# A change to a kernel

A Trainium2 kernel in Tile. Each change is traced through the code before it is run; then its result is given, and at the end why.

## The inputs

From the reference program:

~~~python
D_MODEL = 1024
BATCH = 1
SEQ = 1024
DEPTH = 2
CHUNK = 64
N_META = 16
N_PAD = CHUNK - N_META
N_MIXERS = 2
RMS_EPS = 1e-6
L2_EPS = 1e-6
GDN_QK_HEADS = 8
GDN_V_HEADS = 16
GDN_HEAD_DIM = 128
GDN_CONV = 4
GDN_KEY_DIM = GDN_QK_HEADS * GDN_HEAD_DIM
GDN_VAL_DIM = GDN_V_HEADS * GDN_HEAD_DIM
GDN_QKV_DIM = 2 * GDN_KEY_DIM + GDN_VAL_DIM
GDN_IN = GDN_QKV_DIM + GDN_VAL_DIM + 2 * GDN_V_HEADS
ML_HEADS = 4
ML_QK_DIM = 128
ML_V_DIM = 256
ML_GATE_CAP = 15.0
ML_QK_TOT = ML_HEADS * ML_QK_DIM
ML_V_TOT = ML_HEADS * ML_V_DIM
ML_IN = 2 * ML_QK_TOT + 2 * ML_V_TOT + 2 * ML_HEADS
FFN_DIM = 2816
FFN_CONV = 3
N_GDN_LAYERS = (DEPTH + 1) // 2
N_ML_LAYERS = DEPTH // 2
kernel_name = "hybrid_gdn_mlstm_convffn_trunk"
_drawn_inputs = setup_inputs
def setup_inputs(seed: int = 0) -> dict:
    key = jax.random.key(seed)
    ks = jax.random.split(key, 20)
    f32 = jnp.float32
    nrm = lambda k, shape, s: jax.random.normal(k, shape, f32) * s
    x = nrm(ks[0], (BATCH, SEQ, D_MODEL), 1.0)
    meta_tokens = nrm(ks[1], (N_META, D_MODEL), 1.0)
    norm_w = 1.0 + nrm(ks[2], (DEPTH, 4, D_MODEL), 0.05)
    gdn_w_in = nrm(ks[3], (N_GDN_LAYERS, D_MODEL, GDN_IN), D_MODEL ** -0.5)
    gdn_conv_w = nrm(ks[4], (N_GDN_LAYERS, GDN_CONV, GDN_QKV_DIM), GDN_CONV ** -0.5)
    gdn_a_log = jnp.log(jax.random.uniform(ks[5], (N_GDN_LAYERS, GDN_V_HEADS), f32, 1.0, 16.0))
    dt = jnp.exp(jax.random.uniform(ks[6], (N_GDN_LAYERS, GDN_V_HEADS), f32, np.log(1e-3), np.log(1e-1)))
    gdn_dt_bias = dt + jnp.log(-jnp.expm1(-dt))
    gdn_norm_w = 1.0 + nrm(ks[7], (N_GDN_LAYERS, GDN_HEAD_DIM), 0.05)
    gdn_w_out = nrm(ks[8], (N_GDN_LAYERS, GDN_VAL_DIM, D_MODEL), GDN_VAL_DIM ** -0.5)
    ml_w_in = nrm(ks[9], (N_ML_LAYERS, D_MODEL, ML_IN), D_MODEL ** -0.5)
    ig_b = nrm(ks[10], (N_ML_LAYERS, ML_HEADS), 0.1)
    fg_b = jnp.linspace(3.0, 6.0, ML_HEADS, dtype=f32)[None] + nrm(ks[11], (N_ML_LAYERS, ML_HEADS), 0.1)
    ml_gate_b = jnp.concatenate([ig_b, fg_b], -1)
    ml_norm_w = 1.0 + nrm(ks[12], (N_ML_LAYERS, ML_V_TOT), 0.05)
    ml_w_out = nrm(ks[13], (N_ML_LAYERS, ML_V_TOT, D_MODEL), ML_V_TOT ** -0.5)
    ffn_w_up = nrm(ks[14], (DEPTH, D_MODEL, 2 * FFN_DIM), D_MODEL ** -0.5)
    ffn_conv_w = nrm(ks[15], (DEPTH, FFN_CONV, 2 * FFN_DIM), FFN_CONV ** -0.5)
    ffn_conv_b = nrm(ks[16], (DEPTH, 2 * FFN_DIM), 0.01)
    ffn_w_down = nrm(ks[17], (DEPTH, FFN_DIM, D_MODEL), FFN_DIM ** -0.5)
    return {"x": x, "meta_tokens": meta_tokens, "norm_w": norm_w,
            "gdn_w_in": gdn_w_in, "gdn_conv_w": gdn_conv_w, "gdn_a_log": gdn_a_log,
            "gdn_dt_bias": gdn_dt_bias, "gdn_norm_w": gdn_norm_w, "gdn_w_out": gdn_w_out,
            "ml_w_in": ml_w_in, "ml_gate_b": ml_gate_b, "ml_norm_w": ml_norm_w, "ml_w_out": ml_w_out,
            "ffn_w_up": ffn_w_up, "ffn_conv_w": ffn_conv_w, "ffn_conv_b": ffn_conv_b, "ffn_w_down": ffn_w_down}
def setup_inputs(seed=0):
    import zlib
    import numpy as np
    out = dict(_drawn_inputs(seed))
    spreads = {}
    factors = {'ffn_conv_b': 4.202}
    for name, (base, spread) in spreads.items():
        noise = np.random.default_rng([zlib.crc32(name.encode()), seed]).standard_normal(out[name].shape)
        drawn = base * np.exp(spread * noise) if base else spread * noise
        out[name] = __import__('jax').numpy.asarray(drawn.astype(out[name].dtype))
    for name, factor in factors.items():
        out[name] = (out[name] * factor).astype(out[name].dtype)
    return out
~~~

## The kernel

This version passes the check below. Parts that the changes do not touch are left out, as marked.

~~~python
from itertools import islice
import numpy as np
import concourse.bass as bass
import concourse.tile as tile
from concourse import mybir
from concourse.masks import make_identity
F32 = mybir.dt.float32
F32R = mybir.dt.float32r
F16 = mybir.dt.float16
AF = mybir.ActivationFunctionType
ALU = mybir.AluOpType
PSUM = bass.MemoryType.PSUM
DRAM = bass.MemoryType.DRAM
P = 128
D = 1024
KD = D // P
SEQ = 1024
NMETA = 16
NTOK = NMETA + SEQ
BS = 348
NB = 3
TP = NB * BS
CH = 116
NC_B = BS // CH
NCH = TP // CH
NQK = 8
NV = 16
GDN_COLS = 6176
GDN_T = 48
ML_H = 4
ML_T = 24
FFN = 2816
NF = FFN // P
EPS = 1e-6
LEVELS = (2, 4, 8, 16, 32, 64)
def weave(*parts):
    live = [[g, max(n, 1), 0] for g, n in parts]
    while live:
        p = min(live, key=lambda p: (p[2] + 0.5) / p[1])
        try:
            next(p[0])
            p[2] += 1
        except StopIteration:
            live.remove(p)
def run(g):
    for _ in g:
        pass
class Trunk:
    def __init__(self, tc, a):
        self.tc, self.nc, self.a = tc, tc.nc, a
    def page(self, tag, name, bufs, dt=F32):
        return self.pool.tile([P, BS], dt, tag=tag, name=name, bufs=bufs)
    def split_weights(self, src, name, km=None, cols=P):
        nc = self.nc
        n = km[0] * km[1] if km else KD
        hi = self.pw.tile([P, KD, P], F32R, tag="whi", name=f"whi_{name}")[:, :, :cols]
        lo = self.pw.tile([P, KD, P], F32R, tag="wlo", name=f"wlo_{name}")[:, :, :cols]
        half = n // 2
        for i in range(2):
            sl = slice(i * half, (i + 1) * half)
            raw = self.pw.tile([P, KD // 2, P], F32, tag="raw", name=f"raw_{name}_{i}", bufs=2)[:, :half, :cols]
            if km:
                kh = km[0] // 2
                nc.sync.dma_start(raw.rearrange("p (k m) c -> p k m c", k=kh), src[:, i * kh : (i + 1) * kh])
            else:
                nc.sync.dma_start(raw, src[:, sl])
            nc.scalar.copy(hi[:, sl], raw)
            nc.gpsimd.tensor_tensor(lo[:, sl], raw, hi[:, sl].bitcast(F32), ALU.subtract)
        return hi, lo
    def split_act(self, src, hi, lo, lo_engine=None):
        nc = self.nc
        nc.scalar.copy(hi, src)
        (lo_engine or nc.vector).tensor_tensor(lo, src, hi.bitcast(F32), ALU.subtract)
    def mm3(self, out, w, x, k0, start, stop):
        nc = self.nc
        nc.tensor.matmul(out, w[0], x[0], start=start, stop=False)
        nc.tensor.matmul(out, w[0], x[1], start=False, stop=False)
        nc.tensor.matmul(out, w[1], x[0], start=False, stop=stop)
    def project(self, w, b, name, rows=P):
        ps = self.ps.tile([P, 512], F32, tag="pj", name=f"pj_{name}_{b}", bufs=2)
        for k in range(KD):
            self.mm3(ps[:rows, :BS], (w[0][:, k, :], w[1][:, k, :]), self.x[b][k], k, k == 0, k == KD - 1)
        return ps[:rows, :BS]
    def rstd(self, ps, scale, eps, name, tag="rs", bufs=2):
        nc = self.nc
        t = self.page(tag, f"rs_{name}", bufs)
        nc.scalar.activation(t, ps, AF.Ln, bias=self.const(eps), scale=scale)
        nc.scalar.activation(t, t, AF.Exp, scale=-0.5)
        return t
    def const(self, v):
        return self.consts[v]
    def scratch(self, name):
        return self.page("ast", name, 3)
    def feature_sum(self, pages, name):
        nc = self.nc
        ps = self.ps.tile([P, 512], F32, tag="sp", name=f"fs_{name}", bufs=2)
        for m in range(0, len(pages), 2):
            sq = [self.scratch(f"sq_{name}_{m + i}") for i in range(2)]
            for i in range(2):
                nc.scalar.activation(sq[i], pages[m + i], AF.Square)
            nc.gpsimd.tensor_tensor(sq[0], sq[0], sq[1], ALU.add)
            nc.tensor.matmul(ps[:, :BS], self.ones, sq[0], start=m == 0, stop=m + 2 == len(pages))
        return ps[:, :BS]
    def pre_norm(self, hs, b, row, name):
        nc = self.nc
        out = []
        for m in range(KD):
            hi = self.page("A", f"xh_{name}_{b}_{m}", 48, F32R)
            lo = self.page("A", f"xl_{name}_{b}_{m}", 48, F32R)
            w = self.nw[:, row, m : m + 1]
            nc.scalar.activation(hi, hs[m], AF.Copy, scale=w)
            nc.vector.scalar_tensor_tensor(lo, hs[m], w, hi.bitcast(F32), ALU.mult, ALU.subtract)
            out.append((hi, lo))
        return out, self.rstd(self.feature_sum(hs, f"{name}{b}"), 1.0 / D, EPS, f"{name}{b}", "rx", 3)
    def boundary(self, mix, b, post, pre, name):
        nc = self.nc
        hs = []
        for m in range(KD):
            h = self.fp.tile([P, BS], F32, tag="hs", name=f"hs_{name}_{b}_{m}", bufs=KD)
            nc.sync.dma_start(h, self.hs_src[b][m])
            hs.append(h)
        r = self.rstd(self.feature_sum(mix, f"o{name}{b}"), 1.0 / D, EPS, f"o{name}{b}")
        last = pre is None
        new_src = []
        for m in range(KD):
            nc.vector.scalar_tensor_tensor(mix[m], mix[m], self.nw[:, post, m : m + 1], r, ALU.mult, ALU.mult)
            (nc.vector if m % 2 else nc.gpsimd).tensor_tensor(hs[m], hs[m], mix[m], ALU.add)
            if last:
                t0 = max(NMETA - b * BS, 0)
                t1 = min(NTOK - b * BS, BS)
                o0 = b * BS + t0 - NMETA
                nc.sync.dma_start(self.a["out"][m * P : (m + 1) * P, o0 : o0 + t1 - t0], hs[m][:, t0:t1])
            else:
                d = self.pd.tile([P, BS], F32, tag=f"hs_{name}_{b}_{m}", name=f"hsd_{name}_{b}_{m}", bufs=1)
                nc.sync.dma_start(d, hs[m])
                new_src.append(d)
        if last:
            return None
        self.new_src.append(new_src)
        return self.pre_norm(hs, b, pre, name)
    def out_group(self, g, ks, last, w, inputs, acc, name, post, pre, tag):
        nc = self.nc
        n = len(ks)
        def slab(mp):
            t = self.split_weights(
                w[ks[0] : ks[0] + n, :, 2 * mp : 2 * mp + 2, :].rearrange("k p m c -> p k m c"), f"{name}{g}_{mp}", (n, 2)
            )
            return t
        def unit(b, m, t):
            ps = self.ps.tile([P, 512], F32, tag="pj", name=f"op_{name}_{g}_{b}_{m}", bufs=2)
            for i, k in enumerate(ks):
                self.mm3(ps[:, :BS], (t[0][:, 2 * i + m % 2, :], t[1][:, 2 * i + m % 2, :]), inputs(k, b), i, i == 0, i == n - 1)
            if g == 0:
                acc[b][m] = self.page(tag, f"acc_{name}_{b}_{m}", self.bufs[tag])
                nc.vector.tensor_copy(acc[b][m], ps[:, :BS])
            else:
                with self.tc.high_priority(3000 if last else 0):
                    nc.vector.tensor_tensor(acc[b][m], acc[b][m], ps[:, :BS], ALU.add)
        slabs = [slab(mp) for mp in range(KD // 2)]
        if last:
            self.new_src, nxt = [], []
            ins = nc.scalar.preload_act_table_set("natural_log_exp_and_others")
            self.order(ins, self.last_act)
        for b in range(NB):
            for m in range(KD):
                unit(b, m, slabs[m // 2])
                yield
            if last:
                nxt.append(self.boundary(acc[b], b, post, pre, name))
        if last:
            self.hs_src = self.new_src
            self.x, self.r = zip(*nxt) if pre is not None else (None, None)
    def gate_rows(self, w, b, name):
        row = self.core.tile([P, BS], F32, tag="e", name=f"grow_{name}_{b}", bufs=3)[:32]
        self.nc.vector.tensor_tensor(row, self.project(w, b, f"g{name}", rows=32), self.r[b][:32], ALU.mult)
        return row
    def gates_columns(self, rows, name):
        nc = self.nc
        cols = self.core.tile([CH, BS], F32, tag="att", name=f"gcol_{name}", bufs=4)[:, : NCH * 32]
        pt = self.ps.tile([P, 512], F32, tag="sp", name=f"gt_{name}", bufs=2)
        for c in range(NCH):
            row = rows[c // NC_B][:, c % NC_B * CH : (c % NC_B + 1) * CH]
            nc.tensor.transpose(pt[:CH, c * 32 : (c + 1) * 32], row, self.ident[:32, :32])
        nc.vector.tensor_copy(cols, pt[:CH, : NCH * 32])
        return cols.rearrange("p (c g) -> p c g", g=32)
    def pair(self, n, name, tag="att"):
        t = self.core.tile([CH, BS], F32, tag=tag, name=name, bufs=4)
        return t[:, :n], t[:, n : 2 * n]
    def log1p_exp_neg_abs(self, x, u, z, z2, p):
        nc = self.nc
        nc.scalar.activation(u, x, AF.Abs)
        nc.scalar.activation(u, u, AF.Exp, scale=-1.0)
        nc.vector.tensor_scalar(z, u, 2.0, None, ALU.add)
        nc.vector.reciprocal(z, z)
# ... lines 195 to 202 left out
    def decay_tables(self, g, li, n, name):
        nc = self.nc
        w = n * NCH
        mk = lambda s, p=CH: self.tp.tile([p, n, NCH], F32, tag=f"dt_{s}", name=f"dt_{s}_{name}", bufs=1)
        f = lambda t: t.rearrange("p h c -> p (h c)")
        pg = self.ps.tile([P, 512], F32, tag="sp", name=f"cum_{name}", bufs=2)
        nc.tensor.matmul(pg[:CH, :w], self.tri, g, start=True, stop=True)
        G, s1, nE, kt, gt = mk("G"), mk("s1"), mk("nE"), mk("kt"), mk("gt", P)
        nc.vector.tensor_copy(f(G), pg[:CH, :w])
        pl = self.ps.tile([P, 512], F32, tag="sp", name=f"tot_{name}", bufs=2)
        nc.tensor.matmul(pl[:, :w], self.ones[:CH, :], g, start=True, stop=True)
        nc.scalar.activation(f(gt), pl[:, :w], AF.Exp)
        nc.vector.tensor_tensor(f(s1), li, f(G), ALU.subtract)
        nc.vector.tensor_tensor(f(kt), pl[:CH, :w], f(s1), ALU.add)
        nc.scalar.activation(f(kt), f(kt), AF.Exp)
# ... lines 218 to 220 left out
    def decay_block(self, tb, li, h, b, name, rows_bias=None):
        nc = self.nc
        pr = self.ps.tile([P, 512], F32, tag="sp", name=f"row_{name}", bufs=2)
# ... lines 224 to 226 left out
        eG = self.core.tile([P, BS], F32, tag="e", name=f"eG_{name}", bufs=3)
        nc.scalar.activation(eG, pr[:, :BS], AF.Exp)
        E = self.core.tile([CH, BS], F32, tag="e", name=f"E_{name}", bufs=3)
# ... lines 230 to 235 left out
    def score_block(self, lhs, rhs, mask, name):
        nc = self.nc
        ps = self.ps.tile([P, 512], F32, tag="sp", name=f"sc_{name}", bufs=2)
        for c in range(NC_B):
            sl = slice(c * CH, (c + 1) * CH)
            nc.tensor.matmul(ps[:CH, sl], lhs[:, sl], rhs[:, sl], start=True, stop=True)
        out = self.core.tile([CH, BS], F32, tag=f"sc_{name[:2]}", name=f"scs_{name}", bufs=1)
        v = lambda t: t.rearrange("p (c i) -> p c i", c=NC_B)
        nc.vector.tensor_tensor(v(out), v(ps[:CH, :BS]), mask.unsqueeze(1).broadcast_to([CH, NC_B, CH]), ALU.mult)
        return out
    def gdn_gates(self, rows):
        nc = self.nc
        cols = self.gates_columns(rows, "gdn")
        w = NV * NCH
        hc = lambda t: t.rearrange("p (h c) -> p h c", c=NCH)
        swap = lambda lo: cols[:, :, lo : lo + NV].rearrange("p c h -> p h c")
        bx, ax = self.pair(w, "gd_x")
        u, z = self.pair(w, "gd_u")
        z2, p = self.pair(w, "gd_p")
        g, _ = self.pair(w, "gd_g", "qd")
        lb = self.tp.tile([CH, NV, NCH], F32, tag="lb", name="gd_lb", bufs=1)
# ... lines 257 to 259 left out
        lbf = lb.rearrange("p h c -> p (h c)")
        nc.vector.scalar_tensor_tensor(lbf, bx, 0.0, p, ALU.min, ALU.subtract)
        self.log1p_exp_neg_abs(ax, u, z, z2, p)
        nc.vector.scalar_tensor_tensor(g, ax, 0.0, p, ALU.max, ALU.add)
        nc.vector.tensor_tensor(hc(g), hc(g), self.nea.unsqueeze(2).broadcast_to([CH, NV, NCH]), ALU.mult)
        return lb, self.decay_tables(g, lbf, NV, "gdn")
    def gdn(self):
# ... lines 267 to 271 left out
        tiles = lambda h: [h, NQK + h, 2 * NQK + 2 * h, 2 * NQK + 2 * h + 1, 32 + 2 * h, 32 + 2 * h + 1]
        def project(n):
            h, part = divmod(n, NB)
            if part < 2:
                if h + 1 < NQK:
                    t = tiles(h + 1)
                    yield from self.gdn_project(h + 1, t[2 * part : 2 * part + 2], 2 * part)
                    if part == 1:
                        self.burst([y for i in range(4) for y in self.pages_of[h + 1, i]], self.last, AF.Silu)
            elif h + 1 < NQK:
                yield from self.gdn_project(h + 1, tiles(h + 1)[4:], 4)
                self.burst([y for i in (4, 5) for y in self.pages_of[h + 1, i]], self.last, AF.Silu)
        wg = self.split_weights(a["gdn_gate_w"], "gdn_gates", None, 32)
        t0 = tiles(0)
        ws = [self.split_weights(a["gdn_w_in"][t], f"gi{t}") for t in t0[:3]]
        rows = []
        for b in range(NB):
            rows.append(self.gate_rows(wg, b, "gdn"))
            for i in range(3):
                self.gdn_unit(0, i, t0[i], ws[i], b)
        lb, tb = self.gdn_gates(rows)
        run(self.gdn_project(0, t0[3:4], 3))
        self.burst([y for i in range(4) for y in self.pages_of[0, i]], self.last, AF.Silu)
        def first():
            yield from self.gdn_project(0, tiles(0)[4:], 4)
            self.burst([y for i in (4, 5) for y in self.pages_of[0, i]], self.last, AF.Silu)
        weave((self.gdn_prepare(0, tb, lb), 13), (first(), 6))
        out = self.gdn_out([0, 1, 2])
        for n in range(n_all):
            parts = [(self.gdn_recur(n, tb), 15)]
            if n + 1 < n_all:
                parts.insert(0, (self.gdn_prepare(n + 1, tb, lb), 13))
            if n:
                parts.append((self.gdn_finish(n - 1), 2))
            parts.append((project(n), 6) if n < n_all - NB else (islice(out, 16), 16))
            weave(*parts)
        weave((self.gdn_finish(n_all - 1), 2), (out, 24))
    def conv(self, pool, ps, y, taps, bias, key, b, name, bufs):
        nc = self.nc
        K = taps.shape[1]
        u = pool.tile([P, K - 1 + BS], F32, tag="u", name=f"u_{name}", bufs=bufs)
        nc.vector.tensor_tensor(u[:, K - 1 :], ps, self.r[b], ALU.mult)
        old = self.tails.pop(key, None)
        if old is None:
            nc.gpsimd.memset(u[:, : K - 1], 0.0)
        else:
            nc.gpsimd.tensor_copy(u[:, : K - 1], old)
        if b < NB - 1:
            tail = pool.tile([P, K - 1], F32, tag="tail", name=f"tail_{name}", bufs=6)
            nc.gpsimd.tensor_copy(tail, u[:, BS:])
            self.tails[key] = tail
        nc.scalar.activation(y, u[:, K - 1 :], AF.Identity, scale=taps[:, K - 1 : K], bias=0.0 if bias is None else bias)
        for j in range(K - 2, -1, -1):
            ins = nc.vector.scalar_tensor_tensor(y, u[:, j : j + BS], taps[:, j : j + 1], y, ALU.mult, ALU.add)
        return ins
    def gdn_unit(self, h, i, t, w, b):
        nc = self.nc
        ps = self.project(w, b, f"gi{t}")
        y = self.page("C", f"gy_{t}_{b}", self.c_pages)
        self.pages_of.setdefault((h, i), []).append(y)
        if i >= 4:
            self.last = nc.vector.tensor_tensor(y, ps, self.r[b], ALU.mult)
        else:
            self.last = self.conv(self.core, ps, y, self.cw[:, t, :], None, t, b, f"g{t}_{b}", 2)
    def gdn_project(self, h, tiles, i0):
        for i, t in enumerate(tiles):
            w = self.split_weights(self.a["gdn_w_in"][t], f"gi{t}")
            for b in range(NB):
                self.gdn_unit(h, i0 + i, t, w, b)
                yield
    def burst(self, pages, after, func):
        tc, nc = self.tc, self.nc
        with tc.high_priority(100000):
            prev = after
            for y in pages:
                ins = nc.scalar.activation(y, y, func)
                self.order(ins, prev)
                prev = ins
            self.last_act = nc.scalar.preload_act_table_set("natural_log_exp_and_others")
            self.order(self.last_act, prev)
    def order(self, later, earlier):
        self.tc.add_manual_dep(
            later.ins,
            earlier.ins.name,
            mybir.DependencyInfo(mybir.DependencyClass.NoSync, mybir.DependencyReason.DATA),
            reason="issue order",
        )
    def gdn_prepare(self, n, tb, lb):
# ... lines 360 to 362 left out
        nm = f"{h}_{b}"
        ksq = self.scratch(f"ksq_{nm}")
        nc.scalar.activation(ksq, k, AF.Square)
        ps = self.ps.tile([P, 512], F32, tag="sp", name=f"kn_{nm}", bufs=2)
        nc.tensor.matmul(ps[:, :BS], self.ones, ksq, start=True, stop=True)
        rk = self.rstd(ps[:, :BS], 1.0, EPS, f"k{nm}")
        nc.vector.tensor_tensor(k, k, rk, ALU.mult)
        yield
# ... lines 371 to 374 left out
        at, qd, invs = [], [], []
        XT = [None, None]
        for i in range(2):
            vh = 2 * h + i
            E, eG = self.decay_block(tb, lb, vh, b, f"{vh}_{b}")
            invs.append(self.inverse(kk, E, f"{vh}_{b}", i, XT))
            next(invs[i])
            att = core.tile([CH, BS], F32, tag="att", name=f"att_{vh}_{b}", bufs=4)
            nc.gpsimd.tensor_tensor(att, qk, E, ALU.mult)
            at.append(att)
            qe = core.tile([P, BS], F32, tag="qd", name=f"qd_{vh}_{b}", bufs=4)
            nc.gpsimd.tensor_tensor(qe, q, eG, ALU.mult)
            qd.append(qe)
            yield
        while invs:
# ... lines 390 to 394 left out
    def gdn_recur(self, n, tb):
# ... lines 396 to 398 left out
        at, qd, XT = self.blocks[n]
# ... lines 400 to 403 left out
        def turn(c):
            cc = b * NC_B + c
            sl = slice(c * CH, (c + 1) * CH)
            kts[c] = core.tile([CH, 2, P], F32, tag="ktb", name=f"ktb_{nm}_{c}", bufs=2)
            vts[c] = core.tile([CH, 2, P], F32, tag="vt", name=f"vt_{nm}_{c}", bufs=2)
            pt = self.ps.tile([P, 512], F32, tag="sp", name=f"tr_{nm}_{c}", bufs=2)
            for i, t in enumerate((k, v0, v1)):
                nc.tensor.transpose(pt[:CH, i * P : (i + 1) * P], t[:, sl], self.ident)
            nc.scalar.copy(vts[c], pt[:CH, P : 3 * P].rearrange("p (i d) -> p i d", i=2))
            nc.vector.tensor_tensor(
                kts[c],
                pt[:CH, :P].unsqueeze(1).broadcast_to([CH, 2, P]),
                tb["kt"][:, 2 * h : 2 * h + 2, cc : cc + 1].broadcast_to([CH, 2, P]),
                ALU.mult,
            )
        o = core.tile([P, 2, BS], F32, tag="o", name=f"o_{nm}", bufs=2)
        def outputs(c, S, wv):
            sl = slice(c * CH, (c + 1) * CH)
            po = self.ps.tile([P, 512], F32, tag="sp", name=f"oc_{nm}_{c}", bufs=2)
            for i in range(2):
                os = po[:, i * CH : (i + 1) * CH]
                if S is not None:
                    nc.tensor.matmul(os, S[:, i, :], qd[i][:, sl], start=True, stop=False)
                nc.tensor.matmul(os, wv[:, i, :], at[i][:, sl], start=S is None, stop=True)
            nc.scalar.copy(o[:, :, sl], po[:, : 2 * CH].rearrange("p (i t) -> p i t", i=2))
        waiting = None
        turn(0); turn(1)
        yield
        for c in range(NC_B):
            S = self.S
            cc = b * NC_B + c
            sl = slice(c * CH, (c + 1) * CH)
            cn = f"{nm}_{c}"
            if S is None:
                r = [vts[c][:, i, :] for i in range(2)]
            else:
                ps = self.ps.tile([P, 512], F32, tag="sp", name=f"ks_{cn}", bufs=2)
                nc.tensor.matmul(ps[:CH, : 2 * P], k[:, sl], S.rearrange("p i d -> p (i d)"), start=True, stop=True)
                r = []
                for i in range(2):
                    rt = core.tile([CH, P], F32, tag=f"r{i}", name=f"r{i}_{cn}", bufs=1)
                    nc.vector.scalar_tensor_tensor(
                        rt, ps[:CH, i * P : (i + 1) * P], tb["nE"][:, 2 * h + i, cc : cc + 1], vts[c][:, i, :], ALU.mult, ALU.add
                    )
                    r.append(rt)
                yield
            pw = self.ps.tile([P, 512], F32, tag="sp", name=f"w_{cn}", bufs=2)
            for i in range(2):
                nc.tensor.matmul(pw[:CH, i * P : (i + 1) * P], XT[i][:, sl], r[i], start=True, stop=True)
            wv = core.tile([CH, 2, P], F32, tag="wv", name=f"wv_{cn}", bufs=2)
            nc.vector.tensor_copy(wv.rearrange("p i d -> p (i d)"), pw[:CH, : 2 * P])
            if c + 2 < NC_B:
                turn(c + 2)
            yield
            if cc < NCH - 1:
                pn = self.ps.tile([P, 512], F32, tag="sp", name=f"S_{cn}", bufs=2)
                for i in range(2):
                    nc.tensor.matmul(pn[:, i * P : (i + 1) * P], kts[c][:, i, :], wv[:, i, :], start=True, stop=True)
                Sn = core.tile([P, 2, P], F32, tag="S", name=f"St_{cn}", bufs=2)
                if S is None:
                    nc.vector.tensor_copy(Sn.rearrange("p i d -> p (i d)"), pn[:, : 2 * P])
                else:
                    for i in range(2):
                        nc.vector.scalar_tensor_tensor(
                            Sn[:, i, :], S[:, i, :], tb["gt"][:, 2 * h + i, cc : cc + 1], pn[:, i * P : (i + 1) * P], ALU.mult, ALU.add
# ... lines 469 to 477 left out
        qsq = core.tile([P, BS], F32, tag="qsq", name=f"qsq_{nm}", bufs=1)
        nc.scalar.activation(qsq, q, AF.Square, scale=float(np.sqrt(P * EPS * P)))
        self.blocks[n] = (o, qsq)
    def gdn_finish(self, n):
        h, b = divmod(n, NB)
        o, qsq = self.blocks.pop(n)
        for i in range(2):
            vh = 2 * h + i
            z = self.pages_of[h, 4 + i][b]
            self.finish_head([o[:, i, :]], [z], [self.gnw], qsq, vh, b, 1.28e-10, f"{vh}_{b}")
            yield
    def finish_head(self, os, zs, ws, extra, k0, b, eps, name):
# ... lines 490 to 492 left out
        for i, o in enumerate(os):
            sq = self.scratch(f"osq_{name}_{i}")
            nc.scalar.activation(sq, o, AF.Square)
            if acc is not None:
                nc.gpsimd.tensor_tensor(sq, sq, acc, ALU.add)
            acc = sq
        ps = self.ps.tile([P, 512], F32, tag="sp", name=f"on_{name}", bufs=2)
        nc.tensor.matmul(ps[:, :BS], self.ones, acc, start=True, stop=True)
        r = self.rstd(ps[:, :BS], 1.0 / (n * P), eps, f"on{name}")
        for i, o in enumerate(os):
            nc.vector.scalar_tensor_tensor(o, o, ws[i], r, ALU.mult, ALU.mult)
            y = self.scratch(f"gy_{name}_{i}")
            nc.gpsimd.tensor_tensor(y, o, zs[i], ALU.mult)
            d = self.pd.tile([P, BS], F32, tag=f"o_{self.sub}_{k0 + i}_{b}", name=f"od_{self.sub}_{k0 + i}_{b}", bufs=1)
            nc.sync.dma_start(d, y)
            self.o_src[k0 + i, b] = d
    def inverse(self, kk, E, name, par, out):
# ... lines 510 to 512 left out
        half = lambda tag, n, dt=F16: core.tile([CH, NC_B, CH], dt, tag=tag, name=f"{tag}_{name}", bufs=n)
# ... lines 514 to 516 left out
        A = core.tile([CH, BS], F32, tag="e", name=f"A_{name}", bufs=3)
        nc.gpsimd.tensor_tensor(A, kk, E, ALU.mult)
        nc.gpsimd.tensor_tensor(al, v3(A), ah, ALU.subtract)
        yield
        I, Ib = self.i16, self.i16.unsqueeze(1).broadcast_to([CH, NC_B, CH])
        X, Z = half("X", 2), half("Z", 2)
        bank = lambda tag, n: self.ps.tile([P, 512], F32, tag=tag, name=f"{tag}_{name}_{n}", bufs=2)[:CH]
# ... lines 524 to 573 left out
        R = half("l0", 2)
# ... lines 575 to 580 left out
        XT = core.tile([CH, BS], F32, tag="XT", name=f"XT_{name}", bufs=4)
        nc.scalar.copy(XT, pf[:, :BS])
        out[par] = XT
    def ml_gates(self, rows):
        nc = self.nc
        cols = self.gates_columns(rows, "ml")
        w = ML_H * NCH
        hc = lambda t: t.rearrange("p (h c) -> p h c", c=NCH)
        li = self.tp.tile([CH, ML_H, NCH], F32, tag="li", name="mg_li", bufs=1)
# ... lines 590 to 592 left out
        p, _ = self.pair(w, "mg_p")
        for t, lo in ((lif, 0), (lf, ML_H)):
            src = cols[:, :, lo : lo + ML_H].rearrange("p c h -> p h c")
            nc.vector.tensor_tensor(hc(t), src, self.mgb[:, lo : lo + ML_H].unsqueeze(2).broadcast_to([CH, ML_H, NCH]), ALU.add)
            nc.scalar.activation(t, t, AF.Tanh, scale=1.0 / 15.0)
            nc.vector.tensor_scalar(t, t, 15.0, None, ALU.mult)
        self.log1p_exp_neg_abs(lf, u, z, z2, p)
        nc.vector.scalar_tensor_tensor(lf, lf, 0.0, p, ALU.min, ALU.subtract)
        return li, self.decay_tables(lf, lif, ML_H, "ml")
    def mlstm(self):
# ... lines 603 to 606 left out
        tiles = lambda h: [h, ML_H + h, 8 + 2 * h, 9 + 2 * h, 16 + 2 * h, 17 + 2 * h]
        def project(n):
            h, part = divmod(n, NB)
            if h + 1 < ML_H:
                yield from self.ml_project(h + 1, tiles(h + 1)[2 * part : 2 * part + 2], 2 * part)
                if part == 2:
                    self.burst([y for i in (4, 5) for y in self.pages_of[h + 1, i]], self.last, AF.Sigmoid)
        def first():
            yield from self.ml_project(0, t0[4:], 4)
            self.burst([y for i in (4, 5) for y in self.pages_of[0, i]], self.last, AF.Sigmoid)
        wg = self.split_weights(a["ml_gate_w"], "ml_gates", None, 32)
        t0 = tiles(0)
        ws = [self.split_weights(a["ml_w_in"][t], f"mi{t}") for t in t0[:3]]
        rows = []
        for b in range(NB):
            rows.append(self.gate_rows(wg, b, "ml"))
            for i in range(3):
                self.ml_unit(0, i, t0[i], ws[i], b)
        li, tb = self.ml_gates(rows)
        run(self.ml_project(0, t0[3:4], 3))
        n_all = ML_H * NB
        weave((self.ml_prepare(0, tb, li), 4), (first(), 6))
        out = self.ml_out([0])
        for n in range(n_all):
            parts = [(self.ml_recur(n, tb), 9), (project(n), 6) if n < n_all - NB else (islice(out, 8), 8)]
            if n + 1 < n_all:
                parts.insert(0, (self.ml_prepare(n + 1, tb, li), 4))
            if n:
                parts.append((self.ml_finish(n - 1), 1))
            weave(*parts)
        weave((self.ml_finish(n_all - 1), 1), (out, 1))
    def ml_unit(self, h, i, t, w, b):
        nc = self.nc
        ps = self.project(w, b, f"mi{t}")
        y = self.page("C", f"my_{t}_{b}", self.c_pages)
        self.pages_of.setdefault((h, i), []).append(y)
        if i == 0:
            self.last = nc.vector.scalar_tensor_tensor(y, ps, float(P) ** -0.5, self.r[b], ALU.mult, ALU.mult)
        else:
            self.last = nc.vector.tensor_tensor(y, ps, self.r[b], ALU.mult)
    def ml_project(self, h, tiles, i0):
        for i, t in enumerate(tiles):
            w = self.split_weights(self.a["ml_w_in"][t], f"mi{t}")
            for b in range(NB):
                self.ml_unit(h, i0 + i, t, w, b)
                yield
    def ml_prepare(self, n, tb, li):
        nc, core = self.nc, self.core
        h, b = divmod(n, NB)
        q, k = self.pages_of[h, 0][b], self.pages_of[h, 1][b]
        nm = f"{h}_{b}"
        qk = self.score_block(k, q, self.m_incl, f"mq{nm}")
        yield
        E, eG = self.decay_block(tb, li, h, b, f"m{nm}")
        at = core.tile([CH, BS], F32, tag="att", name=f"matt_{nm}", bufs=4)
        nc.gpsimd.tensor_tensor(at, qk, E, ALU.mult)
        qd = core.tile([P, BS], F32, tag="qd", name=f"mqd_{nm}", bufs=4)
        nc.gpsimd.tensor_tensor(qd, q, eG, ALU.mult)
        yield
        self.blocks[n] = (at, qd)
    def ml_recur(self, n, tb):
# ... lines 668 to 670 left out
        at, qd = self.blocks[n]
# ... lines 672 to 674 left out
        ktb = core.tile([CH, NC_B, P], F32, tag="ktb", name=f"mktb_{nm}", bufs=2)
        vt = core.tile([CH, NC_B, 3, P], F32, tag="vt", name=f"mvt_{nm}", bufs=2)
        nc.gpsimd.memset(vt[:, :, 2, :], 1.0)
        for c in range(NC_B):
            cc = b * NC_B + c
            sl = slice(c * CH, (c + 1) * CH)
            pt = self.ps.tile([P, 512], F32, tag="px", name=f"mtr_{nm}_{c}", bufs=2)
            for i, t in enumerate((k, v0, v1)):
                nc.tensor.transpose(pt[:CH, i * P : (i + 1) * P], t[:, sl], self.ident)
            nc.scalar.copy(vt[:, c, :2, :], pt[:CH, P : 3 * P].rearrange("p (i d) -> p i d", i=2))
            nc.vector.tensor_scalar(ktb[:, c, :], pt[:CH, :P], tb["kt"][:, h, cc : cc + 1], None, ALU.mult)
            yield
        o = core.tile([P, 3, BS], F32, tag="o", name=f"mo_{nm}", bufs=2)
        fl = lambda t: t.rearrange("p i d -> p (i d)")
        for c in range(NC_B):
            S = self.S
# ... lines 691 to 693 left out
            po = self.ps.tile([P, 512], F32, tag="pp", name=f"moc_{cn}", bufs=2)
            for i in range(3):
                os = po[:, i * CH : (i + 1) * CH]
                if S is not None:
                    nc.tensor.matmul(os, S[:, i, :], qd[:, sl], start=True, stop=False)
                nc.tensor.matmul(os, vt[:, c, i, :], at[:, sl], start=S is None, stop=True)
            nc.scalar.copy(o[:, :, sl], po[:, : 3 * CH].rearrange("p (i t) -> p i t", i=3))
            yield
            if cc < NCH - 1:
                pn = self.ps.tile([P, 512], F32, tag="pp", name=f"mS_{cn}", bufs=2)
                nc.tensor.matmul(pn[:, : 3 * P], ktb[:, c, :], fl(vt[:, c, :, :]), start=True, stop=True)
                Sn = core.tile([P, 3, P], F32, tag="S", name=f"mSt_{cn}", bufs=2)
                if S is None:
                    nc.vector.tensor_copy(fl(Sn), pn[:, : 3 * P])
                else:
                    nc.vector.scalar_tensor_tensor(fl(Sn), fl(S), tb["gt"][:, h, cc : cc + 1], pn[:, : 3 * P], ALU.mult, ALU.add)
                self.S = Sn
# ... lines 711 to 726 left out
    def gdn_out(self, groups):
        return self.mixer_out(groups, NV, self.a["gdn_w_out"], "go", 1, 2)
    def ml_out(self, groups):
        return self.mixer_out(groups, 2 * ML_H, self.a["ml_w_out"], "mo", 5, 6)
    def mixer_out(self, groups, nk, w_out, name, post, pre):
        nc = self.nc
        if groups[0] == 0:
# ... lines 734 to 746 left out
    def ffn(self, L, post, pre):
# ... lines 748 to 750 left out
        def unit(j, half, w, b):
            t = half * NF + j
            ps = self.project(w, b, f"fu{L}_{t}")
            y = self.fp.tile([P, BS], F32, tag="fy", name=f"fy_{L}_{t}_{b}", bufs=5)
# ... lines 755 to 764 left out
        weights = lambda j, half: self.split_weights(a["ffn_w_up"][L, half * NF + j], f"fu{L}_{half * NF + j}")
# ... lines 766 to 781 left out
        for g, ks in enumerate(groups):
            make(ks)
            run(self.out_group(g, ks, g == len(groups) - 1, a["ffn_w_down"][L], lambda k, b: mids[k, b], acc, f"f{L}", post, pre, "C"))
    def ffn_constants(self, L):
        self.fcw = self.fp.tile([P, 2 * NF, 3], F32, name=f"fcw_{L}")
        self.fcb = self.fp.tile([P, 2 * NF], F32, name=f"fcb_{L}")
        self.nc.sync.dma_start(self.fcw, self.a["ffn_conv_w"][:, L])
        self.nc.sync.dma_start(self.fcb, self.a["ffn_conv_b"][:, L])
    def page_m(self, name, dt=F32):
        return self.fp.tile([P, BS], dt, tag="M", name=name, bufs=25)
    def run(self, ctx):
        tc, nc, a = self.tc, self.nc, self.a
        self.c_pages = 24
        self.bufs = dict(A=48, C=self.c_pages)
        self.pool = ctx.enter_context(tc.tile_pool(name="pages", bufs=1))
        self.pw = ctx.enter_context(tc.tile_pool(name="weights", bufs=4))
        self.pc = ctx.enter_context(tc.tile_pool(name="constants", bufs=1))
        self.pd = ctx.enter_context(tc.tile_pool(name="spill", bufs=1, space=DRAM))
        self.ps = ctx.enter_context(tc.tile_pool(name="psum", bufs=1, space=PSUM))
        pc = self.pc
        ld = lambda n, shape, dt=F32: self._load(n, shape, dt)
        self.ident = pc.tile([P, P], F32, name="ident")
        make_identity(nc, self.ident)
        self.ones = pc.tile([P, P], F32, name="ones")
        nc.vector.memset(self.ones, 1.0)
        self.i16 = pc.tile([CH, CH], F16, name="i16")
        nc.vector.tensor_copy(self.i16, self.ident[:CH, :CH])
        self.tri = ld("tri", [CH, CH])
        self.m_incl = ld("tri", [CH, CH], name="m_incl") if False else self.tri
        self.m_strict = ld("m_strict", [CH, CH])
        self.m0 = ld("m0", [CH, CH], F16)
        mw = a["mlev"].shape[1]
        ml = ld("mlev", [CH, mw], F16)
        self.mlev, o = [], 0
        for s in LEVELS:
            n = {2: 58, 4: 56, 8: 56, 16: 64, 32: 64, 64: 64}[s]
            self.mlev.append(ml[:, o : o + n])
            o += n
        self.nw = ld("norm_w", [P, 8, KD])
# ... lines 821 to 828 left out
        self.consts = {}
        vals = (EPS, 1.28e-10)
        ct = pc.tile([P, len(vals)], F32, name="cvals")
        for i, v in enumerate(vals):
            nc.vector.memset(ct[:, i : i + 1], v)
            self.consts[v] = ct[:, i : i + 1]
        self.hs_src = [[a["hs0"][b, m] for m in range(KD)] for b in range(NB)]
        def phase(name, bufs=1):
            return tc.tile_pool(name=name, bufs=bufs, reuse_waits="tile")
        first = []
        self.tails = {}
        for b in range(NB):
            hs = []
            for m in range(KD):
                h = self.page("C", f"hs_in_{b}_{m}", self.c_pages)
                nc.sync.dma_start(h, self.hs_src[b][m])
                hs.append(h)
            first.append(self.pre_norm(hs, b, 0, "in"))
        self.x, self.r = zip(*first)
        with phase("gdn_tables") as self.tp, phase("gdn_core") as self.core:
            self.plev = []
            for s in LEVELS:
                t = self.core.tile([CH, NC_B, CH], F16, tag=f"pl{s}", name=f"pl{s}", bufs=1)
                nc.gpsimd.memset(t, 0.0)
                self.plev.append(t)
            self.sub = "g"
            self.gdn()
        with phase("ffn0") as self.fp:
            self.ffn_constants(0)
            run(self.gdn_out([3]))
# ... lines 859 to 866 left out
    def _load(self, n, shape, dt=F32, name=None):
        t = self.pc.tile(shape, dt, name=name or f"c_{n}")
        self.nc.sync.dma_start(t, self.a[n])
        return t
def constants():
# ... lines 872 to 879 left out
    for s in LEVELS:
        rows = np.arange(CH)[:, None]
        n = {2: 58, 4: 56, 8: 56, 16: 64, 32: 64, 64: 64}[s]
        cols = np.arange(CH + 64)
        cols = cols[(cols // s) % 2 == 0][:n][None, :]
        parts.append(((rows // (2 * s) == cols // (2 * s)) & ((rows // s) % 2 == 1)).astype(np.float16))
    c["mlev"] = np.concatenate(parts, 1)
    return c
def arrange(x, meta_tokens, norm_w, gdn_w_in, gdn_conv_w, gdn_a_log, gdn_dt_bias, gdn_norm_w, gdn_w_out, ml_w_in, ml_gate_b, ml_norm_w, ml_w_out, ffn_w_up, ffn_conv_w, ffn_conv_b, ffn_w_down):
    f = lambda t: np.ascontiguousarray(t)
    hs = np.concatenate([meta_tokens, x[0], np.zeros((TP - NTOK, D), x.dtype)], 0)
    o = {}
    o["hs0"] = f(hs.reshape(NB, BS, KD, P).transpose(0, 2, 3, 1))
    cols = lambda w, n: f(w[:, : n * P].reshape(KD, P, n, P).transpose(2, 1, 0, 3))
    rows = lambda w: f(w.reshape(-1, P, KD, P))
    pad32 = lambda w: f(np.concatenate([w, np.zeros((D, 32 - w.shape[1]), w.dtype)], 1).reshape(KD, P, 32).transpose(1, 0, 2))
    o["gdn_w_in"] = cols(gdn_w_in[0], GDN_T)
    o["gdn_gate_w"] = pad32(gdn_w_in[0][:, GDN_T * P :])
    o["gdn_w_out"] = rows(gdn_w_out[0])
    o["ml_w_in"] = cols(ml_w_in[0], ML_T)
    o["ml_gate_w"] = pad32(ml_w_in[0][:, ML_T * P :])
    o["ml_w_out"] = rows(ml_w_out[0])
    o["ffn_w_up"] = np.stack([cols(ffn_w_up[l], 2 * NF) for l in range(2)])
    o["ffn_w_down"] = np.stack([rows(ffn_w_down[l]) for l in range(2)])
    o["norm_w"] = f(norm_w.reshape(8, KD, P).transpose(2, 0, 1))
    o["gdn_conv_w"] = f(gdn_conv_w[0].reshape(4, 32, P).transpose(2, 1, 0))
# ... lines 906 to 914 left out
def build(nc, arrays):
    from contextlib import ExitStack
    a = {}
    for n, v in arrays.items():
        a[n] = nc.dram_tensor(f"in_{n}_dram", v.shape, mybir.dt.from_np(v.dtype), kind="ExternalInput").ap()
    a["out"] = nc.dram_tensor("out_0_dram", (D, SEQ), F32, kind="ExternalOutput").ap()
    with tile.TileContext(nc) as tc, ExitStack() as ctx:
        Trunk(tc, a).run(ctx)
def kernel(**inputs):
    import concourse.bacc as bacc
    from concourse.bass_utils import run_bass_kernel_spmd
    nc = bacc.Bacc("TRN2", target_bir_lowering=False, num_devices=1)
    arrays = arrange(**{n: np.asarray(v) for n, v in inputs.items()})
    build(nc, arrays)
    r = run_bass_kernel_spmd(nc, [{f"in_{n}_dram": v for n, v in arrays.items()}], core_ids=[0])
    out = r.results[0]["out_0_dram"]
    return np.ascontiguousarray(out.T)[None]
~~~

## The check

Each version is built for the chip and then run in the instruction-level simulator with its race detector on. The run must end, and the outputs must be finite and agree with the reference within bounds. A version can fail by a data race, a semaphore race, a deadlock, NaN or inf, wrong values, a read of memory that it has not written, or a refusal by the build. The simulator fills memory that was never written with NaN and refuses most reads of bytes that still belong to an earlier tile. Tile gives a tile its slot at its first write; tiles of one tag take their slots in the order in which the code first writes them, while other ready work may be reordered; a deadlock over slots is found when the kernel is built.

## Change 1, to the kernel above

~~~diff
--- before.py
+++ after.py
@@ -101,17 +101,30 @@
             nc.gpsimd.tensor_tensor(sq[0], sq[0], sq[1], ALU.add)
             nc.tensor.matmul(ps[:, :BS], self.ones, sq[0], start=m == 0, stop=m + 2 == len(pages))
         return ps[:, :BS]
-    def pre_norm(self, hs, b, row, name):
-        nc = self.nc
+    def pre_norm(self, hs, b, row, name, late):
+        nc = self.nc
+        r = None if late else self.rstd(self.feature_sum(hs, f"{name}{b}"), 1.0 / D, EPS, f"{name}{b}")
         out = []
         for m in range(KD):
             hi = self.page("A", f"xh_{name}_{b}_{m}", 48, F32R)
             lo = self.page("A", f"xl_{name}_{b}_{m}", 48, F32R)
             w = self.nw[:, row, m : m + 1]
-            nc.scalar.activation(hi, hs[m], AF.Copy, scale=w)
-            nc.vector.scalar_tensor_tensor(lo, hs[m], w, hi.bitcast(F32), ALU.mult, ALU.subtract)
+            if late:
+                nc.scalar.activation(hi, hs[m], AF.Copy, scale=w)
+                nc.vector.scalar_tensor_tensor(lo, hs[m], w, hi.bitcast(F32), ALU.mult, ALU.subtract)
+            else:
+                y = self.scratch(f"xs_{name}_{b}_{m}")
+                nc.vector.scalar_tensor_tensor(y, hs[m], w, r, ALU.mult, ALU.mult)
+                self.split_act(y, hi, lo, nc.gpsimd if m % 3 == 2 else nc.vector)
             out.append((hi, lo))
-        return out, self.rstd(self.feature_sum(hs, f"{name}{b}"), 1.0 / D, EPS, f"{name}{b}", "rx", 3)
+        if late:
+            r = self.rstd(self.feature_sum(hs, f"{name}{b}"), 1.0 / D, EPS, f"{name}{b}", "rx", 3)
+        return out, r
+    def take(self, out, ps, b, copy=None):
+        r = self.r[b]
+        if r is None:
+            return (copy or self.nc.vector.tensor_copy)(out, ps)
+        return self.nc.vector.tensor_tensor(out, ps, r[: out.shape[0]], ALU.mult)
     def boundary(self, mix, b, post, pre, name):
         nc = self.nc
         hs = []
@@ -137,7 +150,7 @@
         if last:
             return None
         self.new_src.append(new_src)
-        return self.pre_norm(hs, b, pre, name)
+        return self.pre_norm(hs, b, pre, name, True)
     def out_group(self, g, ks, last, w, inputs, acc, name, post, pre, tag):
         nc = self.nc
         n = len(ks)
@@ -172,7 +185,7 @@
             self.x, self.r = zip(*nxt) if pre is not None else (None, None)
     def gate_rows(self, w, b, name):
         row = self.core.tile([P, BS], F32, tag="e", name=f"grow_{name}_{b}", bufs=3)[:32]
-        self.nc.vector.tensor_tensor(row, self.project(w, b, f"g{name}", rows=32), self.r[b][:32], ALU.mult)
+        self.take(row, self.project(w, b, f"g{name}", rows=32), b)
         return row
     def gates_columns(self, rows, name):
         nc = self.nc
@@ -310,7 +323,7 @@
         nc = self.nc
         K = taps.shape[1]
         u = pool.tile([P, K - 1 + BS], F32, tag="u", name=f"u_{name}", bufs=bufs)
-        nc.vector.tensor_tensor(u[:, K - 1 :], ps, self.r[b], ALU.mult)
+        self.take(u[:, K - 1 :], ps, b, nc.scalar.copy)
         old = self.tails.pop(key, None)
         if old is None:
             nc.gpsimd.memset(u[:, : K - 1], 0.0)
@@ -320,7 +333,7 @@
             tail = pool.tile([P, K - 1], F32, tag="tail", name=f"tail_{name}", bufs=6)
             nc.gpsimd.tensor_copy(tail, u[:, BS:])
             self.tails[key] = tail
-        nc.scalar.activation(y, u[:, K - 1 :], AF.Identity, scale=taps[:, K - 1 : K], bias=0.0 if bias is None else bias)
+        nc.scalar.activation(y, ps if self.r[b] is None else u[:, K - 1 :], AF.Identity, scale=taps[:, K - 1 : K], bias=0.0 if bias is None else bias)
         for j in range(K - 2, -1, -1):
             ins = nc.vector.scalar_tensor_tensor(y, u[:, j : j + BS], taps[:, j : j + 1], y, ALU.mult, ALU.add)
         return ins
@@ -330,7 +343,7 @@
         y = self.page("C", f"gy_{t}_{b}", self.c_pages)
         self.pages_of.setdefault((h, i), []).append(y)
         if i >= 4:
-            self.last = nc.vector.tensor_tensor(y, ps, self.r[b], ALU.mult)
+            self.last = self.take(y, ps, b)
         else:
             self.last = self.conv(self.core, ps, y, self.cw[:, t, :], None, t, b, f"g{t}_{b}", 2)
     def gdn_project(self, h, tiles, i0):
@@ -427,7 +440,7 @@
                 nc.tensor.matmul(os, wv[:, i, :], at[i][:, sl], start=S is None, stop=True)
             nc.scalar.copy(o[:, :, sl], po[:, : 2 * CH].rearrange("p (i t) -> p i t", i=2))
         waiting = None
-        turn(0); turn(1)
+        turn(0)
         yield
         for c in range(NC_B):
             S = self.S
@@ -452,8 +465,8 @@
                 nc.tensor.matmul(pw[:CH, i * P : (i + 1) * P], XT[i][:, sl], r[i], start=True, stop=True)
             wv = core.tile([CH, 2, P], F32, tag="wv", name=f"wv_{cn}", bufs=2)
             nc.vector.tensor_copy(wv.rearrange("p i d -> p (i d)"), pw[:CH, : 2 * P])
-            if c + 2 < NC_B:
-                turn(c + 2)
+            if c + 1 < NC_B:
+                turn(c + 1)
             yield
             if cc < NCH - 1:
                 pn = self.ps.tile([P, 512], F32, tag="sp", name=f"S_{cn}", bufs=2)
@@ -643,7 +656,7 @@
         if i == 0:
             self.last = nc.vector.scalar_tensor_tensor(y, ps, float(P) ** -0.5, self.r[b], ALU.mult, ALU.mult)
         else:
-            self.last = nc.vector.tensor_tensor(y, ps, self.r[b], ALU.mult)
+            self.last = self.take(y, ps, b)
     def ml_project(self, h, tiles, i0):
         for i, t in enumerate(tiles):
             w = self.split_weights(self.a["ml_w_in"][t], f"mi{t}")
@@ -843,7 +856,7 @@
                 h = self.page("C", f"hs_in_{b}_{m}", self.c_pages)
                 nc.sync.dma_start(h, self.hs_src[b][m])
                 hs.append(h)
-            first.append(self.pre_norm(hs, b, 0, "in"))
+            first.append(self.pre_norm(hs, b, 0, "in", False))
         self.x, self.r = zip(*first)
         with phase("gdn_tables") as self.tp, phase("gdn_core") as self.core:
             self.plev = []
~~~

### Trace

1. The diff, hunk by hunk.
 - `pre_norm` gains `late`. When it is false, `rstd` runs first with default tag `rs`, bufs 2, `y` goes in tag `ast`, and `split_act` fills the `A` pages. When it is true, the old body runs with tag `rx`, bufs 3. Both paths end in `return out, r`. A new `take` evacuates PSUM with or without `self.r[b]`.
 - `boundary` passes `True`.
 - `gate_rows` evacuates through `take` into tag `e`, 32 rows.
 - `conv` writes `u` through `take`, and its Identity reads `ps` or `u`.
 - `gdn_unit` uses `take` for i >= 4.
 - `gdn_recur` issues `turn(0)` up front instead of `turn(0); turn(1)`, and `turn(c + 1)` after `wv`; tags `ktb`, `vt`, `sp`.
 - `ml_unit` uses `take`.
 - `run` passes `False` for the three input blocks.

2. What does `pre_norm` return when `late` is false? `r = None if late else self.rstd(...)` binds `r` to a real page. Nothing rebinds it, because the later `if late:` is not taken, and `return out, r` hands it back. After `self.x, self.r = zip(*first)`, `self.r` holds three tiles, none of them None. For GDN, `take` therefore always reaches `tensor_tensor(out, ps, r[: out.shape[0]], ALU.mult)`, and its None branch is never used. Two consequences follow: `x` already carries `r` and is multiplied by it again, and the three tiles stay in use through all of GDN.

3. Slots of those tiles. `rstd(self, ps, scale, eps, name, tag="rs", bufs=2)` calls `self.page(tag, ..., bufs)`. By hand for `run`'s loop:
 - b=0: the `Ln` activation first writes `rs_in0`, slot 0.
 - b=1: `rs_in1`, slot 1.
 - b=2: `rs_in2` is the third tile of a two-slot tag, so it needs `rs_in0` or `rs_in1` released.
 The replaced code passed `"rx", 3` here, one slot per block. The new call leaves those arguments out.

4. When is `rs_in0` released? A release depends on every accessor of the tile. The readers of `rs_in0` are the `Exp` activation in `rstd`, the eight `scalar_tensor_tensor(y, hs[m], w, r, ...)` of block 0, then `gate_rows(wg, 0, "gdn")`, then the `take` in every `gdn_unit(..., b=0)`: through `conv` for i < 4 and directly for i = 4, 5, for all heads that `project` and `first` reach, up to head 7. `rs_in1` has the same readers with b=1.

5. Can those later readers run before `rs_in2` is written? Reader for head 0, i=3, b=0 is `run(self.gdn_project(0, t0[3:4], 3))`. Its `ps` is a `pj` tile, bufs 2, and tiles of one tag are first written in code order. Before it in that order stand `project(wg, 2, "ggdn")` and `gdn_unit(0, 0..2, ..., 2)`. Those matmuls read `self.x[2][k]`, the hi and lo pages that `split_act` fills from `y`, and that `y` is hs times `w` times `rs_in2`. So the `pj` tile of block 0, i=3 is first written only after block 2's `pj` tiles, which need `rs_in2`. `rs_in2` needs a slot that is freed only after that block-0 read. The cycle is closed, and for `rs_in1` it is the same, since its i=3 read also lies behind block 2.

6. Does any reordering break it? High priority is used in `burst` and the last out group only, and it changes neither tag order nor data dependence. Tag `rs` has two slots however the scheduler picks ready work. The lifetime of `rs_in0` extends to projections in later heads whichever lines are left out in `gdn_gates` or `gdn_prepare`. In addition, `gdn_prepare` asks for `rs` again with `self.rstd(ps[:, :BS], 1.0, EPS, f"k{nm}")`, which could not get a slot either, and its results precede the later heads' reads.

7. The values, if it could run: projections would carry r squared. On real tokens the input rows are roughly unit normal over 1024 features, so r is near 1 with a few per cent spread. Pad rows are zero, so r there is about 1000 times a zero product. This would be a second, smaller fault, met later than a scheduling failure.

8. New operands. `split_act` on `nc.gpsimd` for m = 2, 5 reads SBUF `y` and `hi` and writes SBUF `lo`, with no PSUM involved. In `take`, VectorE has `ps` in PSUM and `r` in SBUF, one PSUM input; `r[:32]` matches `rows=32` in `gate_rows`. The Identity's PSUM branch is dead, because `self.r[b]` is never None. `ast` has three slots: a `y` is released after its split, and the squares are released after their uses, so the tag drains.

9. `gdn_recur`. `turn(0)` fills `kts[0]`, `vts[0]` before c=0. After `wv` of c=0, `turn(1)` writes slot 1, and c=1 reads it. After c=1, `turn(2)` needs the `ktb` slot of c=0, last read by the `pn` matmuls of c=0, already issued and dependent on nothing later. At c=2, `c + 1 < 3` is false. Every index is filled before its read.

10. `ml_unit` and `boundary`. With `True`, `rx` keeps three slots and the old order, so `take` multiplies by `r` as the replaced line did.

11. Weighing. The `rs` cycle of steps 3 to 5 exists on every schedule and should be met while the slots are allocated, before any value is computed. The double scaling of step 7 ranks behind it. The forecast is a deadlock over the slots of tag `rs`, reported when the kernel is built.

Verdict before the run: it deadlocks (chance of passing: 3 in 100).

### Result

The version deadlocked.

~~~text
DeadlockException: Deadlock detected!
Tile raw_gi32_0_1047 (needed by I-1048, InstDMACopy from kernel.py::66) is waiting for a slot of tag 'raw' of pool 'weights' (bufs=2); all of that tag's slots are held by raw_gi17_0_913, raw_gi17_1_917.
Tile whi_gi17_911 (needed by I-915, InstTensorCopy from kernel.py::67) is waiting for a slot of tag 'whi' of pool 'weights' (bufs=4); all of that tag's slots are held by whi_gdn_gates_399, whi_gi0_409, whi_gi16_429, whi_gi8_419.
Tile rs_in2_330 (needed by I-331, InstActivation from kernel.py::87) is waiting for a slot of tag 'rs' of pool 'pages' (bufs=2); all of that tag's slots are held by rs_in0_146, rs_in1_238.
If the tiles on a line above must be live at the same time, raise bufs= for their tag or give some of them another tag.
  line 941, in kernel: build(nc, arrays)
  line 934, in build: with tile.TileContext(nc) as tc, ExitStack() as ctx:
~~~

## Trying a fix

Steps 2 to 5 found this: rs_in2_330 waits while rs_in0_146 and rs_in1_238 hold both slots of tag rs (bufs=2). Early pre_norm must return None, since its pages already carry r; a third slot would leave step 7's double scaling.

~~~diff
--- before.py
+++ after.py
@@ -120,5 +120,5 @@
         if late:
             r = self.rstd(self.feature_sum(hs, f"{name}{b}"), 1.0 / D, EPS, f"{name}{b}", "rx", 3)
-        return out, r
+        return out, r if late else None
     def take(self, out, ps, b, copy=None):
         r = self.r[b]
~~~

Each input block's r is now read only by its eight scaling instructions, so rs_in0 frees its slot before rs_in2 needs one, and the projections are scaled once. The patch opens take's None branch: ScalarE copies PSUM into u and Identity reads ps itself, while self.last becomes a tensor_copy, still an instruction that order accepts. The whi and raw waits should follow from the same blockage. Left-out readers of self.r and the new turn order remain smaller risks. Chance of passing: 90 in 100.

The patched version passed the check.

The pass confirms the cycle and that the `whi` and `raw` waits came from it; the patched version was not run on a chip. The patch cures the fault and gives up nothing of the change. `run`, where `self.r` is bound, could have supplied the None instead. "read only by its eight scaling instructions" is inexact: `nc.scalar.activation(t, t, AF.Exp, scale=-0.5)` reads the page first. "`self.last` becomes a `tensor_copy`" holds for i >= 4 alone; for i < 4 it is still the last instruction of `conv`. A third slot would leave more than the double scaling: by step 6, the three scales would hold all three slots when `gdn_prepare` asks for one of the same tag. No such version was run. The new `turn` order was not tested alone.

## Why change 1 failed

The deciding rule comes from Tile's release rule, which the message bears out: a tile holds its slot until its last accessor, also when that accessor reaches it through a returned value. Before the change the input blocks' scales lived just as long, but the call passed `"rx", 3`, one slot per block, and their pages did not carry `r`, so the projections' multiplication was the only one.

On a chip. The build stops while the instructions are being ordered, so no program exists and nothing reaches a chip.

The trace in hindsight. Steps 2 to 5 decided it: the returned `r`, two slots, three tiles, and block-0 reads behind block 2's projections. The result also bears out step 6, that no reordering breaks the cycle.

Step 6's last sentence holds through slots, not data. The projections of `project(n)` take no value from `gdn_prepare`, but each head writes 18 pages of tag `C`, which has 24, so after head 1's first six pages a later head reuses pages that the earlier head frees only once its blocks have gone through `gdn_prepare` and `gdn_recur`. The cycle of steps 3 to 5 needs none of this.

Step 9 rests partly on left-out lines of `gdn_recur`, where `self.S` is likely set.

Step 7's second fault, scaling by `r` twice, was never run by itself; the patched version lacks it, since `self.r` holds None for GDN. Step 8's "dead" Identity branch on `ps` becomes live there.

To carry over. When a change moves a tile to another tag or drops its `bufs` argument, count how many tiles of that tag stay live until their last reader, including readers reached through a returned value, and compare that with the slots.
